# A change to a kernel

A Trainium2 kernel in raw Bass. Each change is traced through the code before it is run; then its result is given, and at the end why.

## The inputs

From the reference program:

~~~python
D_MODEL = 1024
BATCH = 1
SEQ = 256
DEPTH = 2
GRID_W = 64
Q_BLOCK = 128
HEAD_DIM = 64
ROPE_THETA = 10000.0
EPS = 1e-6
NEG_INF = -1e30
A_HEADS = 8
A_KV_HEADS = 2
B_HEADS = 8
B_BRANCHES = ((128, 1), (512, 4), (2048, 16))
NUM_BUCKETS = 32
REL_MAX_DISTANCE = 1024
C_HEADS = 16
C_Q_RANK = 256
C_KV_RANK = 128
C_NOPE_DIM = 64
C_ROPE_DIM = 32
C_V_DIM = 64
D_FF = 4 * D_MODEL
A_Q_W = A_HEADS * HEAD_DIM
A_KV_W = A_KV_HEADS * HEAD_DIM
B_W = B_HEADS * HEAD_DIM
AB_IN_W = A_Q_W + 2 * A_KV_W + 3 * B_W
AB_OUT_IN = A_Q_W + B_W
C_DOWN_W = C_Q_RANK + C_KV_RANK + C_ROPE_DIM
C_QK_DIM = C_NOPE_DIM + C_ROPE_DIM
C_OUT_IN = C_HEADS * C_V_DIM
N_EVEN = (DEPTH + 1) // 2
N_ODD = DEPTH // 2
N_MIXERS = 4
RMS_EPS = 1e-6
D_FF_2 = ((8 * D_MODEL // 3 + 255) // 256) * 256
DA_HEAD_DIM = 64
DA_HEADS = D_MODEL // (2 * DA_HEAD_DIM)
DA_QBLOCK = 128
RT_HEADS = 4
RT_KEY_DIM = D_MODEL // RT_HEADS
RT_VAL_DIM = 2 * RT_KEY_DIM
RT_CHUNK = 128
SG_WIDTH = 3 * D_MODEL
SG_GROUPS = 8
def setup_inputs(seed=0):
    out = dict(first_inputs(seed))
    for name, value in second_inputs(seed + 1).items():
        if name != "x":
            out[name + "_2"] = value
    return out
def setup_inputs(seed=0):
    import zlib
    import numpy as np
    out = dict(_drawn_inputs(seed))
    spreads = {}
    factors = {'norm_mix_g': 4.603,
     'a_q_norm_g': 8.0,
     'a_k_norm_g': 8.0,
     'c_q_norm_g': 8.0,
     'c_kv_norm_g': 4.633,
     'ffn1_norm_2': 3.913,
     'ffn2_norm_2': 5.488,
     'da_q_gain_2': 7.313,
     'da_k_gain_2': 7.709,
     'da_subln_2': 10.739,
     'rt_subln_2': 58.045}
    for name, (base, spread) in spreads.items():
        noise = np.random.default_rng([zlib.crc32(name.encode()), seed]).standard_normal(out[name].shape)
        drawn = base * np.exp(spread * noise) if base else spread * noise
        out[name] = __import__('jax').numpy.asarray(drawn.astype(out[name].dtype))
    for name, factor in factors.items():
        out[name] = (out[name] * factor).astype(out[name].dtype)
    return out
~~~

## The kernel

This version passes the check below. Parts that the changes do not touch are left out, as marked.

~~~python
from contextlib import ExitStack
import math
import numpy as np
import concourse.bass as bass
from concourse import mybir
F32 = mybir.dt.float32
F32R = mybir.dt.float32r
BF16 = mybir.dt.bfloat16
ALU = mybir.AluOpType
ACT = mybir.ActivationFunctionType
AX_X = mybir.AxisListType.X
P = 128
T = 256
TB = T // P
D = 1024
KC = D // P
SLAB = 2048
IN_W = SLAB // KC
# ... lines 19 to 22 left out
WARM = 12
FINAL_Q = 4
HD = 64
A_HEADS, B_HEADS, C_HEADS, DA_HEADS, RT_HEADS = 8, 8, 16, 8, 4
C_NOPE, C_ROPE, C_RANK = 64, 32, 256
C_QK = C_NOPE + C_ROPE
RT_DV = 512
D_FF = 4096
D_FF2 = 2816
NB = 32
BRANCHES = ((128, 1), (512, 4), (2048, 16))
LAM_INIT = 0.8 - 0.6 * math.exp(0.0)
REL = 512
WIN = 384
MLP_G = D_FF // IN_W
SWI_G = D_FF2 // IN_W
# ... lines 39 to 44 left out
FIRST = {}
_n = 0
for _name, _count in STAGES:
    FIRST[_name] = _n
# ... lines 49 to 56 left out
C_ID, C_ONES, C_BLK, C_ROTA, C_ROTC, C_FLIP = (k * P for k in range(6))
# ... lines 58 to 62 left out
G_AQ, G_AK, G_CQ, G_CKV, G_DQ, G_DK, G_SUB, G_RT = 0, 1, 2, 4, 5, 6, 7, 8
G_ALL = G_RT + RT_HEADS * RT_DV // P
def after(static, i, step):
    return static if i is None else i * step + static
def program(nc, weights, x, gains, columns, consts, rel_bias, lam, scratch, out):
    with ExitStack() as ctx:
        def sb(name, shape, dt=F32):
            return ctx.enter_context(nc.sbuf_tensor(name, shape, dt))
        def sem(name):
            return ctx.enter_context(nc.semaphore(name))
# ... lines 73 to 76 left out
        xn = sb("xn", [P, TB * D])
        xh = sb("xh", [P, KC, T], F32R)
        xl = sb("xl", [P, KC, T], F32R)
        hid = sb("hid", [P, 3, 2 * T])
        hidh = sb("hidh", [P, 3, 2, T], F32R)
# ... lines 82 to 84 left out
        mats = sb("mats", [P, 5 * P])
        tabs = sb("tabs", [P, 2048])
        cols = sb("cols", [P, G_ALL])
        zero = sb("zero", [P, 512], BF16)
        eps = sb("eps", [P, 1])
        ssq = sb("ssq", [P, 3])
        table_sb = sb("table_sb", [P, 1])
        std8 = sb("std8", [P, 2, 8])
        rstd8 = sb("rstd8", [P, 2, 8])
# ... lines 94 to 101 left out
        ls = sb("ls", [P, 8])
        ident, ones, blk, rota, rotc = (mats[:, k * P:(k + 1) * P] for k in range(5))
# ... lines 104 to 107 left out
        up = [ctx.enter_context(nc.psum_tensor(f"up{k}", [P, 512], F32)) for k in range(4)]
        accs = ctx.enter_context(nc.psum_tensor("accs", [P, 4, 512], F32))
# ... lines 110 to 113 left out
        x_loaded = sem("x_loaded")
        gain_loaded = sem("gain_loaded")
        mats_loaded = sem("mats_loaded")
# ... lines 117 to 119 left out
        filled = sem("filled")
# ... lines 121 to 132 left out
        def S(name):
            if name not in SEMS:
                SEMS[name] = sem(name)
            return SEMS[name]
        def W(part, n, k, lo, hi, width=IN_W):
            return part[:, n % SPLIT, k * width + lo:k * width + hi]
        def split_high(act, m, i=None):
            act.wait_ge(raw_loaded[m % RAW], after(16 * (m // RAW + 1), i, 16))
            if m >= SPLIT:
                act.wait_ge(slab_used, after(m - SPLIT + 1, i, RAW))
            nc.scalar.copy(whi[:, m % SPLIT, :], raw[:, m % RAW, :]).then_inc(hi_ready, 1)
        def split_low(dve, m, i=None):
            dve.wait_ge(hi_ready, after(m + 1, i, RAW))
            nc.vector.tensor_tensor(wlo[:, m % SPLIT, :], raw[:, m % RAW, :],
                                    whi[:, m % SPLIT, :].bitcast(F32),
                                    ALU.subtract).then_inc(lo_ready, 1)
# ... lines 149 to 167 left out
        def project_out(n, fh, fl, first=False, last=False, blocks=range(TB), halves=range(2)):
# ... lines 169 to 196 left out
        def stay_warm(count):
            for _ in range(count):
                nc.tensor.matmul(up[3][:, :], zero[:, 0:P], zero[:, :], start=True, stop=True)
# ... lines 200 to 222 left out
        def turn_block(pe, q, t):
            for b in (2 * t, 2 * t + 1):
                pe.wait_ge(xn_ready, 3 * q + (1 if t == 0 else b))
                for c in range(4):
                    f = t * D + (4 * (b % 2) + c) * P
                    mm = nc.tensor.transpose(up[b][:, c * P:(c + 1) * P], xn[:, f:f + P], ident)
                mm.then_inc(turned, 1)
# ... lines 230 to 234 left out
        def root_block(act, s, t):
# ... lines 236 to 238 left out
            nc.scalar.activation(std[:, t:t + 1], ssq[:, 2 * t:2 * t + 1], ACT.Sqrt,
                                 bias=half_sum[:, :] if t else eps[:, :],
                                 scale=1.0 / D).then_inc(std_ready, 1)
# ... lines 242 to 247 left out
        def norm_scalar(act, q, s, n):
            nc.scalar.activation(table_sb[:, :], eps[:, :], ACT.Sqrt)
            norms = [s - 1, s] if q == FINAL_Q else [s]
# ... lines 251 to 256 stand in the diff
                if v != norms[0]:
                    square_piece(act, v, 1)
# ... lines 259 to 274 left out
        def take_low(dve, q, t):
            for b in (2 * t, 2 * t + 1):
                dve.wait_ge(xh_ready, 4 * q + b + 1)
                c = 4 * (b % 2)
                nc.vector.tensor_tensor(xl[:, c:c + 4, t * P:(t + 1) * P],
                                        up[b][:, :].rearrange("p (c n) -> p c n", c=4),
                                        xh[:, c:c + 4, t * P:(t + 1) * P].bitcast(F32),
                                        ALU.subtract).then_inc(xl_ready, 1)
        def norm_vector(dve, q, s, n, u=None, factor=1.0):
            def scales(t):
                if q == FINAL_Q:
                    dve.wait_ge(S("final_gain"), 16)
                    scale_block(dve, s - 1, t, h[:, t, :], final_gain, h_ready)
                    if t == 1:
# ... lines 289 to 297 stand in the diff
            half_bias(dve, s - (q == FINAL_Q))
            scales(1)
            take_low(dve, q, 1)
            split_low(dve, n + 1)
# ... lines 302 to 315 left out
        def sum_tokens(dst, squares, heads, first=True, last=True):
            return nc.tensor.matmul(dst, squares, heads, start=first, stop=last)
        def spread(dst, column):
            heads = column.shape[1]
            w = P // heads
            for m in range(heads):
                mm = nc.tensor.matmul(dst[m * w:(m + 1) * w, :], column[:, m:m + 1].broadcast_to([P, w]),
                                      ident, start=True, stop=True)
            return mm
# ... lines 325 to 395 left out
        def feed_vector(dve, name, kind, s, i, per):
# ... lines 397 to 406 left out
            else:
                dve.wait_ge(slab_used, after(n + 1, i, RAW))
# ... lines 409 to 411 left out
            dve.wait_ge(S("feed_hidden_high"), after(FED[name] + g + 1, i, per))
            nc.vector.tensor_tensor(hidl[:, g % per, :, :].rearrange("p a n -> p (a n)"),
# ... lines 414 to 426 stand in the diff
                    if s >= 3:
                        if a["bias"]:
# ... lines 429 to 436 left out
            def turn(u):
# ... lines 438 to 440 left out
                for kb in range(TB):
# ... lines 442 to 454 stand in the diff
                mm.then_inc(S(nm + "_o"), 1)
            for u in range(units + 3):
                if u < units:
# ... lines 458 to 460 left out
                if u >= 3:
                    values(u - 3)
                    if a["sub"] and u % 2 == 0:
# ... lines 464 to 480 stand in the diff
                    for b in range(TB):
                        src = prob[:, slot, b * T:(b + 1) * T] if a["bias"] else sbank(s)[:, b * T:(b + 1) * T]
                        nc.scalar.activation(prob[:, slot, b * T:(b + 1) * T], src, ACT.Exp,
                                             bias=nmx[:, s % 4, b:b + 1], scale=a["scale"],
# ... lines 485 to 490 left out
            for u in range(units + 3):
# ... lines 492 to 495 left out
                if u >= 3 and u % 2 == 0:
# ... lines 497 to 500 left out
                    else:
                        nc.scalar.copy(xh[:, a["chunk"] + c, :], accs[:, c % 2, 0:T]
                                       ).then_inc(S(nm + "_o_high"), 1)
        def sub_scalar(act, a, c):
            nm = a["name"]
# ... lines 506 to 537 stand in the diff
                        if u >= ring:
                            dve.wait_ge(S(nm + "_turned"), u - ring + 1)
                        a["bias"](u, prob[:, slot, :], sbank(s), S(nm + "_biased"))
                        dve.wait_ge(S(nm + "_biased"), s + 1)
                        src = prob[:, slot, :].rearrange("p (b n) -> p b n", b=TB)
                    nc.vector.tensor_reduce(mx[:, s % 4, :], src, AX_X, ALU.max).then_inc(S(nm + "_max"), 1)
                    dve.wait_ge(S(nm + "_max"), s + 1)
                    nc.vector.tensor_scalar(nmx[:, s % 4, :], mx[:, s % 4, :], -a["scale"], None,
                                            ALU.mult).then_inc(S(nm + "_neg_max"), 1)
            def back(u):
                s = u * nm_s
                dve.wait_ge(S(nm + "_exp"), TB * nm_s * (u + 1))
                nc.vector.reciprocal(rden[:, s % 4:s % 4 + nm_s, :], den[:, s % 4:s % 4 + nm_s, :]
                                     ).then_inc(S(nm + "_rden"), 1)
                dve.wait_ge(S(nm + "_rden"), u + 1)
# ... lines 553 to 559 stand in the diff
                                            ALU.mult).then_inc(S(nm + ("_first" if nm_s == 2 else "_probs")), 1)
                if nm_s == 2:
# ... lines 562 to 568 left out
            for u in range(units + 3):
                if u < units:
                    front(u)
                if 1 <= u <= units:
# ... lines 573 to 581 stand in the diff
                                                ALU.subtract).then_inc(S(nm + "_o_low"), 1)
        assert (MLP_G - 1) % 3 == 0
        final_gain = hid[:, 1:3, :].rearrange("p a n -> p (a n)")
        sub_rstd = sb("sub_rstd", [P, 2 * T])[:, :]
        sub_o = sb("sub_o", [P, 2 * T])[:, :]
        def head_out(u):
            return accs[64 * (u % 2):64 * (u % 2) + 64, (u // 2) % 2, 0:T]
        def area(chunk, n):
            return big[:, chunk * T:(chunk + n) * T].rearrange("p (c n) -> p c n", n=T)
        qa, ka, qb, kb_ = area(0, 4), area(4, 1), area(5, 4), area(9, 4)
# ... lines 592 to 598 stand in the diff
            for b in range(TB):
                ins = nc.vector.tensor_tensor(dst[:, b * T:(b + 1) * T], src[:, b * T:(b + 1) * T],
                                              toep[:, u, (1 - b) * P:(1 - b) * P + T], ALU.add)
            ins.then_inc(done, 1)
        def bias_da(u, dst, src, done):
# ... lines 604 to 623 stand in the diff
        qr, kr = area(0, 8), xn[:, :].rearrange("p (c n) -> p c n", n=T)
        vr = big[:, 8 * T:24 * T].rearrange("p (t n) -> p t n", t=TB)
        gr = area(24, 16)
        sq2, rs2, qn2, t2 = (xn[:, k * 512:(k + 1) * 512] for k in range(4))
# ... lines 628 to 681 left out
        def ab_scalar(act):
            for s in range(9):
# ... lines 684 to 689 left out
                if s in (1, 3, 5):
                    j, w = s // 2, width(s // 2)
                    act.wait_ge(S("ab_sum"), j + 1)
                    nc.scalar.activation(std8[:, 0, 0:w // HD], accs[:, 0, 0:w // HD], ACT.Sqrt,
                                         bias=eps[:, :], scale=1.0 / HD).then_inc(S("ab_std"), 1)
        def ab_vector(dve):
            for s in range(9):
                n = n_ab + s
                split_low(dve, n + 2)
                if s in (1, 3, 5):
                    j, w = s // 2, width(s // 2)
# ... lines 701 to 710 stand in the diff
                                              ).then_inc(S("ab_v"), 1)
                if s in (2, 4, 6):
                    j, w = s // 2 - 1, width(s // 2 - 1)
                    dve.wait_ge(S("ab_normed"), j + 1)
                    dst = (qa[:, 2 * j:2 * j + 2, :] if j < 2 else ka[:, :, :])
                    for c in range(w // T):
                        nc.vector.tensor_tensor(dst[:, c, :], qn2[:, c * T:(c + 1) * T], cosA,
                                                ALU.mult).then_inc(S("ab_cos"), 1)
# ... lines 719 to 726 left out
                if s in AB_PLAIN:
                    dve.wait_ge(slab_used, n + 1)
                    if s < 7:
                        at = 2 * (s == 3 or s == 6)
                        dst = (qb if s < 5 else kb_)[:, at:at + 2, :]
                    else:
                        dst = vb[:, :, (s - 7) * IN_W:(s - 6) * IN_W]
                    nc.vector.tensor_copy(dst, up[s % 4][:, :].rearrange("p (c n) -> p c n", c=2)
# ... lines 735 to 753 stand in the diff
                for c in range(4):
                    dve.wait_ge(S("rel_flipped"), 4 * r + c + 1)
                    nc.vector.tensor_copy(toep[:, 4 * r + c, :], up[c][:, 0:WIN]).then_inc(S("rel_taken"), 1)
        heads2 = blk[:, 0:P:HD]
        rel_sb = sb("rel_sb", [NB, B_HEADS])
        hot_sb = sub_rstd[0:NB, :]
        cnt_sb = sub_o[0:B_HEADS, :]
        tab_sb = big[0:B_HEADS, 30 * T:30 * T + REL]
        flip_sb = big[:, 32 * T:32 * T + P]
        n_c = FIRST["c_in"]
        qrot = hid[:, :, :].rearrange("p a n -> p (a n)")
        cqh, cql, ckh, ckl = hidh[:, 0, :, :], hidl[:, 0, :, :], hidh[:, 1, 0, :], hidl[:, 1, 0, :]
# ... lines 766 to 780 stand in the diff
                pe.wait_ge(lo_ready, n + 1)
# ... lines 782 to 814 left out
        def c_scalar(act):
            split_high(act, n_c + 2)
            act.wait_ge(slab_used, n_c + 1)
            nc.scalar.activation(sq2, up[0][:, :], ACT.Square).then_inc(S("c_sq"), 1)
            split_high(act, n_c + 3)
            act.wait_ge(slab_used, n_c + 2)
            nc.scalar.copy(rs2[:, T:2 * T], up[1][:, T:2 * T]).then_inc(S("c_kr"), 1)
# ... lines 822 to 831 stand in the diff
            act.wait_ge(S("c_x"), 2)
            nc.scalar.copy(ckh, sq2[:, 0:T]).then_inc(S("c_xh"), 1)
            for w in range(14):
# ... lines 835 to 849 left out
                elif w < 10:
                    dst, first = (qc, 8 * (w // 3) + 4 * (w % 3)) if w < 6 else (kc, 4 * (w - 6))
# ... lines 852 to 855 left out
                else:
                    t, hf = (w - 10) // 2, (w - 10) % 2
                    nc.scalar.copy(vc[:, t, hf * 512:hf * 512 + 512], bank[:, :]).then_inc(S("c_taken"), 1)
        def c_vector(dve):
# ... lines 860 to 881 stand in the diff
            dve.wait_ge(S("c_kr"), 1)
            nc.vector.tensor_tensor(sub_o[:, 0:T], rs2[:, T:2 * T], cosC, ALU.mult).then_inc(S("c_kmul"), 1)
            nc.vector.tensor_tensor(sub_o[:, T:2 * T], accs[:, 2, 0:T], sinC, ALU.mult).then_inc(S("c_kmul"), 1)
# ... lines 885 to 906 left out
        BANKS6 = [up[k][:, :] for k in range(4)] + [accs[:, k, :] for k in (2, 3)]
        DA_JOB = {0: 0, 1: 1, 3: 2, 4: 3}
# ... lines 909 to 937 left out
        def da_scalar(act):
            with act.Fori(0, 2) as i:
                for j in range(6):
                    n = n_d + j
                    split_high(act, n + 2, i)
                    if j - 1 in DA_JOB:
                        b = DA_JOB[j - 1]
                        act.wait_ge(S("da_sum"), after(b + 1, i, 4))
                        nc.scalar.activation(std8[:, b % 2, :], accs[:, b % 2, 0:8], ACT.Sqrt,
                                             bias=eps[:, :], scale=1.0 / HD).then_inc(S("da_std"), 1)
                    if j in DA_JOB:
                        b = DA_JOB[j]
                        act.wait_ge(slab_used, after(n + 1, i, RAW))
                        nc.scalar.activation(xn[:, (b % 2) * 512:(b % 2 + 1) * 512], BANKS6[j], ACT.Square
                                             ).then_inc(S("da_sq"), 1)
        def da_vector(dve):
            dve.sem_inc(S("da_free"), 6)
            with dve.Fori(0, 2) as i:
                for j in range(6):
                    n = n_d + j
# ... lines 958 to 972 stand in the diff
                        for t in range(TB):
# ... lines 974 to 976 left out
                        ins.then_inc(S("da_free"), 1)
# ... lines 978 to 1091 left out
        def ret_scalar(act):
            for u in range(RT_HEADS):
# ... lines 1094 to 1100 left out
                nc.scalar.activation(std8[:, u % 2, 0:TB], up[u % 2][:, 0:TB], ACT.Sqrt, bias=eps[:, :],
                                     scale=1.0 / RT_DV).then_inc(S("r_std"), 1)
# ... lines 1103 to 1112 left out
        def ret_vector(dve):
# ... lines 1114 to 1121 left out
            for u in range(RT_HEADS):
                if u + 1 < RT_HEADS:
                    decayed(u + 1)
# ... lines 1125 to 1136 stand in the diff
                dve.wait_ge(S("r_normed"), 4 * (u + 1))
                for c in range(2):
# ... lines 1139 to 1149 left out
                if u + 1 < RT_HEADS:
                    split_low(dve, n_ro + 2 * u + 2)
# ... lines 1152 to 1163 stand in the diff
                split_high(act, FIRST[name] + s + 2)
        def out_vector(dve, name):
            for s in range(2):
                split_low(dve, FIRST[name] + s + 2)
# ... lines 1168 to 1174 stand in the diff
            with sp.Fori(0, turns) as i:
                for j in range(RAW):
                    sp.wait_ge(lo_ready, i * RAW + (j + 1))
                    sp.dma_start(raw[:, j, :], weights[bass.ds(i * RAW + (RAW + j), 1), :, :].rearrange(
                        "a p n -> p (a n)")).then_inc(raw_loaded[j], 16)
            for n in range((turns + 1) * RAW, SLABS):
                sp.wait_ge(lo_ready, n - RAW + 1)
# ... lines 1182 to 1187 left out
        def _(pool):
            nc.gpsimd.memset(zero[:, :], 0.0).then_inc(filled, 1)
            nc.gpsimd.memset(eps[:, :], EPS).then_inc(filled, 1)
            pool.dma_start(gain[:, :], gains[0:1, :].broadcast_to([P, D])).then_inc(gain_loaded, 16)
            pool.dma_start(cols[:, :], columns).then_inc(cols_loaded, 16)
            pool.dma_start(lamb[:, :], lam.broadcast_to([P, 4 * HD])).then_inc(lam_loaded, 16)
            pool.wait_ge(S("rel_sum"), 1)
# ... lines 1195 to 1204 stand in the diff
                pool.dma_start(gain[:, :], gains[s:s + 1, :].broadcast_to([P, D])).then_inc(gain_loaded, 16)
                if q == 2:
# ... lines 1207 to 1213 left out
                if q == 6:
                    pool.wait_ge(S("d_biased"), 2 * DA_HEADS)
# ... lines 1216 to 1231 stand in the diff
            attend_scalar(act, att_b)
            out_scalar(act, "ab_out")
            norm_scalar(act, 1, 1, FIRST["mlp0"])
# ... lines 1235 to 1241 left out
            norm_scalar(act, FINAL_Q, 5, FIRST["swi0"])
            run_feed(act, "swi0", "swi", feed_scalar)
            norm_scalar(act, 5, 6, FIRST["da_in"])
# ... lines 1245 to 1250 stand in the diff
            norm_scalar(act, 7, 8, FIRST["swi2"])
            run_feed(act, "swi2", "swi", feed_scalar)
            norm_scalar(act, 8, 9, FIRST["rt_in"])
            rt_scalar(act)
            ret_scalar(act)
            norm_scalar(act, 9, 10, FIRST["swi3"])
# ... lines 1257 to 1265 stand in the diff
            toeplitz_vector(dve)
            attend_vector(dve, att_a)
# ... lines 1268 to 1279 left out
            norm_vector(dve, 5, 6, FIRST["da_in"], 4, 0.5)
            da_vector(dve)
# ... lines 1282 to 1287 stand in the diff
            norm_vector(dve, 7, 8, FIRST["swi2"], 6, 0.5)
            run_feed(dve, "swi2", "swi", feed_vector)
# ... lines 1290 to 1294 left out
            for p in range(len(PIECES)):
# ... lines 1296 to 1305 stand in the diff
            toeplitz_tensor(pe)
            attend_tensor(pe, att_a)
# ... lines 1308 to 1317 left out
            run_feed_tensor(pe, "swi0", "swi", FINAL_Q, 5)
# ... lines 1319 to 1324 stand in the diff
            rt_tensor(pe)
# ... lines 1326 to 1353 left out
    count = sum((np.abs(rel) <= w // (2 * d) * d) & (rel % d == 0) for w, d in BRANCHES)
# ... lines 1355 to 1451 left out
~~~

## The check

Each version is built for the chip and then run in the instruction-level simulator with its race detector on. The run must end, and the outputs must be finite and agree with the reference within bounds. A version can fail by a data race, a semaphore race, a deadlock, NaN or inf, wrong values, a read of memory that it has not written, or a refusal by the build. The simulator fills memory that was never written with NaN and refuses most reads of bytes that still belong to an earlier tile. The race detector takes semaphore waits and drains, with what follows from them, as order. Queue order serves between TensorE's matmuls and transposes, except in the row-tile case below; on another engine it does not order a compute instruction's write after an earlier compute instruction's read, whatever the distance. It also counts as data races, when nothing orders them, two engines on one PSUM bank and 32-partition quadrant, reads included; two matmuls from different row tiles of one tiling mode into one bank and quadrant; and two Pool instructions in which different Q7 cores both read or both write the same 16 partitions, the cores being counted from each operand's start partition. A wait on an engine's compute instruction covers its earlier compute instructions. Most reads of SBUF or PSUM bytes last written under another tensor's name are refused, padding included.

## Change 1, to the kernel above

~~~diff
--- before.py
+++ after.py
@@ -251,6 +251,8 @@
             for v in norms:
                 square_piece(act, v, 0)
                 root_block(act, v, 0)
+            if q == 0:
+                split_high(act, n)
             take_high(act, q, 0)
             square_piece(act, norms[0], 1)
             for v in norms:
@@ -289,9 +291,12 @@
                         half_bias(dve, s)
                 dve.wait_ge(gain_loaded, 16 * (q + 1))
                 scale_block(dve, s, t, xn[:, t * D:(t + 1) * D], gain[:, :], xn_ready)
-            split_low(dve, n)
+            if q > 0:
+                split_low(dve, n)
             add_piece(dve, u, 0, n, factor)
             scales(0)
+            if q == 0:
+                split_low(dve, n)
             add_piece(dve, u, 1, n, factor)
             take_low(dve, q, 0)
             add_piece(dve, u, 2, n, factor)
@@ -414,13 +419,13 @@
                                     hid[:, g % per, :],
                                     hidh[:, g % per, :, :].rearrange("p a n -> p (a n)").bitcast(F32),
                                     ALU.subtract).then_inc(S("feed_hidden_low"), 1)
-        prob = xn[:, :].rearrange("p (s n) -> p s n", n=TB * T)
-        PROBS = 4
+        prob4 = xn[:, :].rearrange("p (s n) -> p s n", n=TB * T)
         def sbank(s):
             return (up[0][:, :], up[1][:, :], accs[:, 3, :])[s % 3]
         def attend_tensor(pe, a):
-            nm, nm_s, units = a["name"], a["maps"], a["units"]
-            ring = PROBS // nm_s
+            nm, nm_s, units, prob = a["name"], a["maps"], a["units"], a["prob"]
+            slots = prob.shape[1]
+            ring = slots // nm_s
             def scores(u):
                 for m in range(nm_s):
                     s = u * nm_s + m
@@ -442,13 +447,13 @@
                     for b in range(TB):
                         mm = nc.tensor.transpose(
                             up[2 + u % 2][:, kb * T + b * P:kb * T + (b + 1) * P],
-                            prob[:, u * nm_s % PROBS, b * T + kb * P:b * T + (kb + 1) * P], ident)
+                            prob[:, u * nm_s % slots, b * T + kb * P:b * T + (kb + 1) * P], ident)
                 mm.then_inc(S(nm + "_turned"), 1)
             def values(u):
                 pe.wait_ge(S(nm + "_turned_copy"), u + 1)
                 c = u // 2
                 if c >= 2 and u % 2 == 0:
-                    pe.wait_ge(S(nm + "_o_low"), c - 1)
+                    pe.wait_ge(S(nm + ("_kept" if a["sub"] else "_o_low")), c - 1)
                 for kb in range(TB):
                     mm = nc.tensor.matmul(a["o"](u), a["v"](u, kb), hid[:, u % 2, kb * T:(kb + 1) * T],
                                           start=kb == 0, stop=kb == TB - 1)
@@ -464,17 +469,23 @@
                         sub_sum(pe, a, (u - 3) // 2)
         def sub_sum(pe, a, c):
             pe.wait_ge(S(a["name"] + "_sq"), c + 1)
-            if c >= 1:
-                pe.wait_ge(S(a["name"] + "_sub_std"), c)
-            nc.tensor.matmul(accs[:, 2, :], ones, hid[:, 2, :],
-                             start=True, stop=True).then_inc(S(a["name"] + "_sub_sum"), 1)
+            for m in range(4):
+                mm = sum_tokens(accs[:, 2, 4 * c + m:4 * c + m + 1], hid[:, 2, m * P:(m + 1) * P], ones[:, 0:1])
+            mm.then_inc(S(a["name"] + "_sub_sum"), 1)
+        def sub_tensor(pe):
+            pe.wait_ge(S("d_sub_rstd"), 1)
+            for c in range(4):
+                for m in range(4):
+                    mm = spread(up[c][:, m * P:(m + 1) * P], rstd16[:, 4 * c + m:4 * c + m + 1])
+                mm.then_inc(S("d_sub_spread"), 1)
         def attend_scalar(act, a):
-            nm, nm_s, units = a["name"], a["maps"], a["units"]
-            ring = PROBS // nm_s
+            nm, nm_s, units, prob = a["name"], a["maps"], a["units"], a["prob"]
+            slots = prob.shape[1]
+            ring = slots // nm_s
             def exps(u):
                 for m in range(nm_s):
                     s = u * nm_s + m
-                    slot = s % PROBS
+                    slot = s % slots
                     act.wait_ge(S(nm + "_neg_max"), s + 1)
                     if not a["bias"] and u >= ring:
                         act.wait_ge(S(nm + "_turned"), u - ring + 1)
@@ -506,32 +517,37 @@
             if c >= 1:
                 act.wait_ge(S(nm + "_sub_sum"), c)
             nc.scalar.activation(hid[:, 2, :], accs[:, c % 2, :], ACT.Square).then_inc(S(nm + "_sq"), 1)
-            act.wait_ge(S(nm + "_sub_sum"), c + 1)
-            if c >= 1:
-                act.wait_ge(S(nm + "_o_low"), c)
-            nc.scalar.activation(sub_rstd, accs[:, 2, :], ACT.Sqrt, bias=eps[:, :],
-                                 scale=1.0 / P).then_inc(S(nm + "_sub_std"), 1)
-            act.wait_ge(S(nm + "_sub_o"), c + 1)
-            nc.scalar.copy(xh[:, 2 * c:2 * c + 2, :].rearrange("p a n -> p (a n)"), sub_o
-                           ).then_inc(S(nm + "_o_high"), 1)
-        def sub_vector(dve, a, c):
-            nm = a["name"]
-            dve.wait_ge(S(nm + "_sub_std"), c + 1)
-            nc.vector.reciprocal(sub_rstd, sub_rstd).then_inc(S(nm + "_sub_rstd"), 1)
-            dve.wait_ge(S(nm + "_sub_rstd"), c + 1)
-            nc.vector.scalar_tensor_tensor(sub_o, accs[:, c % 2, :], ls[:, 4:5], sub_rstd,
-                                           ALU.mult, ALU.mult).then_inc(S(nm + "_sub_o"), 1)
-            dve.wait_ge(S(nm + "_o_high"), c + 1)
-            nc.vector.tensor_tensor(xl[:, 2 * c:2 * c + 2, :].rearrange("p a n -> p (a n)"), sub_o,
-                                    xh[:, 2 * c:2 * c + 2, :].rearrange("p a n -> p (a n)").bitcast(F32),
-                                    ALU.subtract).then_inc(S(nm + "_o_low"), 1)
+            nc.scalar.copy(kept[:, c, :], accs[:, c % 2, :]).then_inc(S(nm + "_kept"), 1)
+        std16, rstd16 = (v[:, :, :].rearrange("p a n -> p (a n)") for v in (std8, rstd8))
+        kept = prob4
+        def sub_root(act):
+            act.wait_ge(S("d_sub_sum"), 4)
+            nc.scalar.activation(std16, accs[:, 2, 0:16], ACT.Sqrt, bias=eps[:, :],
+                                 scale=1.0 / P).then_inc(S("d_sub_std"), 1)
+            for c in range(4):
+                act.wait_ge(S("d_sub_o"), c + 1)
+                nc.scalar.copy(xh[:, 2 * c:2 * c + 2, :].rearrange("p a n -> p (a n)"), kept[:, c, :]
+                               ).then_inc(S("d_o_high"), 1)
+        def sub_vector(dve):
+            dve.wait_ge(S("d_sub_std"), 1)
+            nc.vector.reciprocal(rstd16, std16).then_inc(S("d_sub_rstd"), 1)
+            dve.wait_ge(S("d_kept"), 4)
+            for c in range(4):
+                dve.wait_ge(S("d_sub_spread"), c + 1)
+                nc.vector.scalar_tensor_tensor(kept[:, c, :], kept[:, c, :], ls[:, 4:5], up[c][:, :],
+                                               ALU.mult, ALU.mult).then_inc(S("d_sub_o"), 1)
+                dve.wait_ge(S("d_o_high"), c + 1)
+                nc.vector.tensor_tensor(xl[:, 2 * c:2 * c + 2, :].rearrange("p a n -> p (a n)"), kept[:, c, :],
+                                        xh[:, 2 * c:2 * c + 2, :].rearrange("p a n -> p (a n)").bitcast(F32),
+                                        ALU.subtract).then_inc(S("d_o_low"), 1)
         def attend_vector(dve, a):
-            nm, nm_s, units = a["name"], a["maps"], a["units"]
-            ring = PROBS // nm_s
+            nm, nm_s, units, prob = a["name"], a["maps"], a["units"], a["prob"]
+            slots = prob.shape[1]
+            ring = slots // nm_s
             def front(u):
                 for m in range(nm_s):
                     s = u * nm_s + m
-                    slot = s % PROBS
+                    slot = s % slots
                     dve.wait_ge(S(nm + "_scores"), s + 1)
                     src = sbank(s).rearrange("p (b n) -> p b n", b=TB)
                     if a["bias"]:
@@ -553,7 +569,7 @@
                 if nm_s == 2:
                     nc.vector.tensor_scalar(rlam[:, u % 2, :], rden[:, s % 4 + 1, :], ls[:, 3:4], None,
                                             ALU.mult).then_inc(S(nm + "_rlam"), 1)
-                p0 = s % PROBS
+                p0 = s % slots
                 for b in range(TB):
                     pb = prob[:, p0, b * T:(b + 1) * T]
                     nc.vector.tensor_scalar(pb, pb, rden[:, s % 4, b:b + 1], None,
@@ -573,9 +589,7 @@
                     back(u - 1)
                 if u >= 3 and u % 2 == 0:
                     c = (u - 3) // 2
-                    if a["sub"]:
-                        sub_vector(dve, a, c)
-                    else:
+                    if not a["sub"]:
                         dve.wait_ge(S(nm + "_o_high"), c + 1)
                         nc.vector.tensor_tensor(xl[:, a["chunk"] + c, :], accs[:, c % 2, 0:T],
                                                 xh[:, a["chunk"] + c, :].bitcast(F32),
@@ -592,7 +606,8 @@
         va = big[:, 13 * T:14 * T].rearrange("p (t n) -> p t n", t=TB)
         vb = big[:, 14 * T:18 * T].rearrange("p (t n) -> p t n", t=TB)
         toep = big[:, 18 * T:18 * T + B_HEADS * WIN].rearrange("p (h n) -> p h n", h=B_HEADS)
-        toep_rev = hid[:, :, :].rearrange("p a n -> p (a n)")[:, 0:4 * WIN]
+        toep_rev = [hid[:, :, :].rearrange("p a n -> p (a n)")[:, 0:4 * WIN],
+                    hidh[:, :, :, :].rearrange("p s a n -> p (s a n)")[:, 0:4 * WIN].bitcast(F32)]
         def half(u):
             return slice(64 * (u % 2), 64 * (u % 2) + 64)
         def bias_b(u, dst, src, done):
@@ -604,20 +619,20 @@
             slope = 2.0 ** (-8.0 * (u + 1) / DA_HEADS)
             nc.vector.scalar_tensor_tensor(dst, dist, slope * 8.0, src[:, :], ALU.mult,
                                            ALU.add).then_inc(done, 1)
-        att_a = dict(name="a", maps=1, units=A_HEADS, bias=None, scale=HD ** -0.5, chunk=0, sub=False,
+        att_a = dict(name="a", maps=1, prob=prob4, units=A_HEADS, bias=None, scale=HD ** -0.5, chunk=0, sub=False,
                      qk=lambda u, m: (qa[half(u), u // 2, :], ka[half(u), 0, :]),
                      v=lambda u, kb: va[:, kb, 64 * (u % 2):64 * (u % 2) + 64], o=head_out)
-        att_b = dict(name="b", maps=1, units=B_HEADS, bias=bias_b, scale=HD ** -0.5, chunk=4, sub=False,
+        att_b = dict(name="b", maps=1, prob=prob4, units=B_HEADS, bias=bias_b, scale=HD ** -0.5, chunk=4, sub=False,
                      qk=lambda u, m: (qb[half(u), u // 2, :], kb_[half(u), u // 2, :]),
                      v=lambda u, kb: vb[:, kb, 64 * u:64 * u + 64], o=head_out)
         qc, kc = area(0, 16), area(16, 16)
         vc = big[:, 32 * T:40 * T].rearrange("p (t n) -> p t n", t=TB)
-        att_c = dict(name="c", maps=1, units=C_HEADS, bias=None, scale=C_QK ** -0.5, chunk=0, sub=False,
+        att_c = dict(name="c", maps=1, prob=prob4, units=C_HEADS, bias=None, scale=C_QK ** -0.5, chunk=0, sub=False,
                      qk=lambda u, m: (qc[0:C_QK, u, :], kc[0:C_QK, u, :]),
                      v=lambda u, kb: vc[:, kb, 64 * u:64 * u + 64], o=head_out)
         qd, kd = area(0, 8), area(8, 8)
         vd = big[:, 16 * T:24 * T].rearrange("p (t n) -> p t n", t=TB)
-        att_d = dict(name="d", maps=2, units=DA_HEADS, bias=bias_da, scale=HD ** -0.5, chunk=0, sub=True,
+        att_d = dict(name="d", maps=2, prob=area(24, 16).rearrange("p (s a) n -> p s (a n)", a=2), units=DA_HEADS, bias=bias_da, scale=HD ** -0.5, chunk=0, sub=True,
                      qk=lambda u, m: (qd[half(m), u, :], kd[half(m), u, :]),
                      v=lambda u, kb: vd[:, kb, P * u:P * u + P],
                      o=lambda u: accs[:, (u // 2) % 2, (u % 2) * T:(u % 2 + 1) * T])
@@ -701,10 +716,8 @@
                     dve.wait_ge(S("ab_std"), j + 1)
                     nc.vector.reciprocal(rstd8[:, 0, 0:w // HD], std8[:, 0, 0:w // HD]).then_inc(S("ab_rstd"), 1)
                     dve.wait_ge(S("ab_spread"), j + 1)
-                    nc.vector.tensor_copy(rs2[:, 0:w], accs[:, 0, 0:w]).then_inc(S("ab_root"), 1)
-                    dve.wait_ge(S("ab_root"), j + 1)
                     g = cols[:, G_AQ:G_AQ + 1] if j < 2 else cols[:, G_AK:G_AK + 1]
-                    nc.vector.scalar_tensor_tensor(qn2[:, 0:w], up[(s - 1) % 4][:, 0:w], g, rs2[:, 0:w],
+                    nc.vector.scalar_tensor_tensor(qn2[:, 0:w], up[(s - 1) % 4][:, 0:w], g, accs[:, 0, 0:w],
                                                    ALU.mult, ALU.mult).then_inc(S("ab_normed"), 1)
                     if j == 2:
                         nc.vector.tensor_copy(va[:, :, :].rearrange("p t n -> p (t n)"), up[0][:, T:2 * T]
@@ -735,19 +748,20 @@
                                           ).then_inc(S("ab_plain"), 1)
         def table_tensor(pe):
             pe.wait_ge(S("rel_loaded"), 48)
-            nc.tensor.matmul(up[0][0:B_HEADS, :], rel_sb[:, :], hot_sb[:, :], start=True,
+            nc.tensor.matmul(accs[0:B_HEADS, 3, :], rel_sb[:, :], hot_sb[:, :], start=True,
                              stop=True).then_inc(S("rel_table"), 1)
         def toeplitz_tensor(pe):
+            pe.wait_ge(S("flip_loaded"), 16)
             for r in range(2):
                 pe.wait_ge(S("rel_read"), 16 * (r + 1))
                 for c in range(4):
-                    mm = nc.tensor.matmul(up[c][:, 0:WIN], flip_sb, toep_rev[:, c * WIN:(c + 1) * WIN],
+                    mm = nc.tensor.matmul(up[c][:, 0:WIN], flip_sb, toep_rev[r][:, c * WIN:(c + 1) * WIN],
                                           start=True, stop=True)
                     mm.then_inc(S("rel_flipped"), 1)
                 pe.wait_ge(S("rel_taken"), 4 * (r + 1))
         def table_vector(dve):
             dve.wait_ge(S("rel_table"), 1)
-            nc.vector.scalar_tensor_tensor(tab_sb[:, :], up[0][0:B_HEADS, :], 8.0, cnt_sb[:, :],
+            nc.vector.scalar_tensor_tensor(tab_sb[:, :], accs[0:B_HEADS, 3, :], 8.0, cnt_sb[:, :],
                                            ALU.mult, ALU.add).then_inc(S("rel_sum"), 1)
         def toeplitz_vector(dve):
             for r in range(2):
@@ -766,15 +780,22 @@
         def c_tensor(pe):
             first_slabs(pe, n_c, 2)
             pe.wait_ge(S("c_sq"), 1)
-            for c in range(2):
-                mm = nc.tensor.matmul(accs[:, 0, 0:T], ones, sq2[:, c * T:(c + 1) * T], start=c == 0,
-                                      stop=c == 1)
+            for t in range(TB):
+                for c in range(2):
+                    mm = sum_tokens(accs[:, 0, t:t + 1], sq2[:, c * T + t * P:c * T + (t + 1) * P],
+                                    ones[:, 0:1], c == 0, c == 1)
             mm.then_inc(S("c_sum"), 1)
             pe.wait_ge(S("c_sq"), 2)
-            nc.tensor.matmul(accs[:, 1, 0:T], ones, rs2[:, 0:T], start=True, stop=True
-                             ).then_inc(S("c_sum"), 1)
+            for t in range(TB):
+                mm = sum_tokens(accs[:, 1, t:t + 1], rs2[:, t * P:(t + 1) * P], ones[:, 0:1])
+            mm.then_inc(S("c_sum"), 1)
             nc.tensor.matmul(accs[:, 2, 0:T], rotc, rs2[:, T:2 * T], start=True, stop=True
                              ).then_inc(S("c_krot"), 1)
+            for v in range(2):
+                pe.wait_ge(S("c_rstd"), v + 1)
+                for t in range(TB):
+                    mm = spread(accs[:, v, t * P:(t + 1) * P], rstd8[:, v, t:t + 1])
+                mm.then_inc(S("c_spread"), 1)
             pe.wait_ge(S("c_xl"), 2)
             for s in range(2):
                 n = n_c + 2 + s
@@ -822,10 +843,10 @@
             act.wait_ge(S("c_kr"), 1)
             nc.scalar.activation(rs2[:, 0:T], up[1][:, 0:T], ACT.Square).then_inc(S("c_sq"), 1)
             act.wait_ge(S("c_sum"), 1)
-            nc.scalar.activation(qn2[:, 0:T], accs[:, 0, 0:T], ACT.Sqrt, bias=eps[:, :],
+            nc.scalar.activation(std8[:, 0, 0:TB], accs[:, 0, 0:TB], ACT.Sqrt, bias=eps[:, :],
                                  scale=1.0 / C_RANK).then_inc(S("c_std"), 1)
             act.wait_ge(S("c_sum"), 2)
-            nc.scalar.activation(qn2[:, T:2 * T], accs[:, 1, 0:T], ACT.Sqrt, bias=eps[:, :],
+            nc.scalar.activation(std8[:, 1, 0:TB], accs[:, 1, 0:TB], ACT.Sqrt, bias=eps[:, :],
                                  scale=1.0 / P).then_inc(S("c_std"), 1)
             act.wait_ge(S("c_x"), 1)
             nc.scalar.copy(cqh.rearrange("p a n -> p (a n)"), t2).then_inc(S("c_xh"), 1)
@@ -860,22 +881,22 @@
             split_low(dve, n_c + 2)
             split_low(dve, n_c + 3)
             dve.wait_ge(S("c_std"), 1)
-            nc.vector.reciprocal(qn2[:, 0:T], qn2[:, 0:T]).then_inc(S("c_rstd"), 1)
-            dve.wait_ge(S("c_rstd"), 1)
+            nc.vector.reciprocal(rstd8[:, 0, 0:TB], std8[:, 0, 0:TB]).then_inc(S("c_rstd"), 1)
+            dve.wait_ge(S("c_std"), 2)
+            nc.vector.reciprocal(rstd8[:, 1, 0:TB], std8[:, 1, 0:TB]).then_inc(S("c_rstd"), 1)
+            dve.wait_ge(S("c_spread"), 1)
             for c in range(2):
                 ins = nc.vector.scalar_tensor_tensor(t2[:, c * T:(c + 1) * T], up[0][:, c * T:(c + 1) * T],
-                                                     cols[:, G_CQ + c:G_CQ + c + 1], qn2[:, 0:T],
+                                                     cols[:, G_CQ + c:G_CQ + c + 1], accs[:, 0, 0:T],
                                                      ALU.mult, ALU.mult)
             ins.then_inc(S("c_x"), 1)
             dve.wait_ge(S("c_xh"), 1)
             nc.vector.tensor_tensor(cql.rearrange("p a n -> p (a n)"), t2,
                                     cqh.rearrange("p a n -> p (a n)").bitcast(F32),
                                     ALU.subtract).then_inc(S("c_xl"), 1)
-            dve.wait_ge(S("c_std"), 2)
-            nc.vector.reciprocal(qn2[:, T:2 * T], qn2[:, T:2 * T]).then_inc(S("c_rstd"), 1)
-            dve.wait_ge(S("c_rstd"), 2)
+            dve.wait_ge(S("c_spread"), 2)
             nc.vector.scalar_tensor_tensor(sq2[:, 0:T], up[1][:, 0:T], cols[:, G_CKV:G_CKV + 1],
-                                           qn2[:, T:2 * T], ALU.mult, ALU.mult).then_inc(S("c_x"), 1)
+                                           accs[:, 1, 0:T], ALU.mult, ALU.mult).then_inc(S("c_x"), 1)
             dve.wait_ge(S("c_xh"), 2)
             nc.vector.tensor_tensor(ckl, sq2[:, 0:T], ckh.bitcast(F32), ALU.subtract).then_inc(S("c_xl"), 1)
             dve.wait_ge(S("c_krot"), 1)
@@ -958,15 +979,12 @@
                     split_low(dve, n + 2, i)
                     if j - 1 in DA_JOB:
                         b = DA_JOB[j - 1]
-                        rs = xn[:, 1024 + (b % 2) * 512:1536 + (b % 2) * 512]
                         dve.wait_ge(S("da_std"), after(b + 1, i, 4))
                         nc.vector.reciprocal(rstd8[:, b % 2, :], std8[:, b % 2, :]).then_inc(S("da_rstd"), 1)
                         dve.wait_ge(S("da_spread"), after(b + 1, i, 4))
-                        nc.vector.tensor_copy(rs, accs[:, b % 2, :]).then_inc(S("da_root"), 1)
-                        dve.wait_ge(S("da_root"), after(b + 1, i, 4))
                         dst = big[:, bass.ds(i * (4 * T) + (2 * (b // 2) + 8 * (b % 2)) * T, 2 * T)]
                         g = cols[:, G_DQ + b % 2:G_DQ + b % 2 + 1]
-                        nc.vector.scalar_tensor_tensor(dst, BANKS6[j - 1], g, rs, ALU.mult, ALU.mult
+                        nc.vector.scalar_tensor_tensor(dst, BANKS6[j - 1], g, accs[:, b % 2, :], ALU.mult, ALU.mult
                                                        ).then_inc(S("da_free"), 1)
                     if j % 3 == 2:
                         dve.wait_ge(slab_used, after(n + 1, i, RAW))
@@ -1125,12 +1143,10 @@
                 dve.wait_ge(S("r_std"), u + 1)
                 nc.vector.reciprocal(rstd8[:, u % 2, 0:TB], std8[:, u % 2, 0:TB]).then_inc(S("r_rstd"), 1)
                 dve.wait_ge(S("r_spread"), u + 1)
-                nc.vector.tensor_copy(hid[:, 2, T:2 * T], up[u % 2][:, T:2 * T]).then_inc(S("r_root"), 1)
-                dve.wait_ge(S("r_root"), u + 1)
                 for c in range(4):
                     nc.vector.scalar_tensor_tensor(
                         sqr[c // 2][:, (c % 2) * T:(c % 2 + 1) * T], up[2 + c // 2][:, (c % 2) * T:(c % 2 + 1) * T],
-                        cols[:, G_RT + 4 * u + c:G_RT + 4 * u + c + 1], hid[:, 2, T:2 * T], ALU.mult,
+                        cols[:, G_RT + 4 * u + c:G_RT + 4 * u + c + 1], up[u % 2][:, T:2 * T], ALU.mult,
                         ALU.mult).then_inc(S("r_normed"), 1)
                 if u >= 1:
                     split_low(dve, n_ro + 2 * u + 1)
@@ -1152,12 +1168,17 @@
         def features(c):
             return (lambda k: xh[:, c + k, :]), (lambda k: xl[:, c + k, :])
         def out_tensor(pe, name, done, count, q):
-            for d, c in zip(done, count):
-                pe.wait_ge(S(d), c)
+            if done[0] != "d_o_low":
+                for d, c in zip(done, count):
+                    pe.wait_ge(S(d), c)
             for s in range(2):
                 n = FIRST[name] + s
                 pe.wait_ge(lo_ready, n + 1)
+                if done[0] == "d_o_low":
+                    pe.wait_ge(S("d_o_low"), s + 1)
                 project_out(n, *features(2 * s), first=s == 0).then_inc(slab_used, 1)
+            if done[0] == "d_o_low":
+                pe.wait_ge(S("d_o_low"), 4)
             last_slabs(pe, FIRST[name] + 2, features(4), features(6), q)
         def out_scalar(act, name):
             for s in range(3):
@@ -1168,7 +1189,8 @@
         block = ctx.enter_context(nc.Block())
         @block.sync
         def _(sp):
-            sp.dma_start(h[:, :, :], x[0].rearrange("(t p) n -> p t n", p=P)).then_inc(x_loaded, 16)
+            for t in range(TB):
+                sp.dma_start(h[:, t, :], x[0, t * P:(t + 1) * P, :]).then_inc(x_loaded, 16)
             for n in range(RAW):
                 sp.dma_start(raw[:, n, :], weights[n]).then_inc(raw_loaded[n], 16)
             turns = SLABS // RAW - 1
@@ -1195,10 +1217,8 @@
             pool.dma_start(scratch[:, :], tab_sb[:, :]).then_inc(S("rel_stored"), 16)
             pool.wait_ge(S("rel_stored"), 16)
             for r in range(2):
-                if r:
-                    pool.wait_ge(S("rel_flipped"), 4)
                 src = bass.AP(scratch.tensor, 4 * r * REL, [[1, P], [REL, 4], [1, WIN]])
-                pool.dma_start(toep_rev.rearrange("p (h n) -> p h n", h=4), src).then_inc(S("rel_read"), 16)
+                pool.dma_start(toep_rev[r].rearrange("p (h n) -> p h n", h=4), src).then_inc(S("rel_read"), 16)
             for q in range(1, 10):
                 pool.wait_ge(xn_ready, 3 * q)
                 s = q if q < FINAL_Q else q + 1
@@ -1216,16 +1236,15 @@
                     pool.dma_start(tabs[:, :], consts[:, C_DEC:C_ALL]).then_inc(S("decay_loaded"), 16)
         @block.scalar
         def _(act):
+            act.dma_start(mats[:, :], consts[:, 0:5 * P]).then_inc(mats_loaded, 16)
             act.dma_start(rel_sb[:, :], rel_bias).then_inc(S("rel_loaded"), 16)
             act.dma_start(hot_sb, consts[0:NB, C_HOT:C_HOT + REL]).then_inc(S("rel_loaded"), 16)
             act.dma_start(cnt_sb, consts[0:B_HEADS, C_CNT:C_CNT + REL]).then_inc(S("rel_loaded"), 16)
-            act.dma_start(mats[:, :], consts[:, 0:5 * P]).then_inc(mats_loaded, 16)
-            act.dma_start(flip_sb[:, :], consts[:, C_FLIP:C_FLIP + P]).then_inc(mats_loaded, 16)
+            act.dma_start(flip_sb[:, :], consts[:, C_FLIP:C_FLIP + P]).then_inc(S("flip_loaded"), 16)
             act.dma_start(tabs[:, 0:C_DEC - C_TAB], consts[:, C_TAB:C_DEC]).then_inc(tabs_loaded, 16)
             act.wait_ge(filled, 2)
-            act.wait_ge(x_loaded, 16)
+            act.wait_ge(x_loaded, 16 * TB)
             act.sem_inc(h_ready, len(PIECES))
-            split_high(act, 0)
             norm_scalar(act, 0, 0, FIRST["ab_in"])
             ab_scalar(act)
             attend_scalar(act, att_a)
@@ -1245,6 +1264,7 @@
             da_scalar(act)
             lambda_scalar(act)
             attend_scalar(act, att_d)
+            sub_root(act)
             out_scalar(act, "da_out")
             norm_scalar(act, 6, 7, FIRST["swi1"])
             run_feed(act, "swi1", "swi", feed_scalar)
@@ -1257,9 +1277,9 @@
             run_feed(act, "swi3", "swi", feed_scalar)
         @block.vector
         def _(dve):
+            norm_vector(dve, 0, 0, FIRST["ab_in"])
             dve.wait_ge(S("rel_loaded"), 48)
             table_vector(dve)
-            norm_vector(dve, 0, 0, FIRST["ab_in"])
             dve.wait_ge(cols_loaded, 16)
             dve.wait_ge(tabs_loaded, 16)
             ab_vector(dve)
@@ -1282,6 +1302,7 @@
             lambda_vector(dve)
             dve.wait_ge(S("lam_step"), 3)
             attend_vector(dve, att_d)
+            sub_vector(dve)
             out_vector(dve, "da_out")
             norm_vector(dve, 6, 7, FIRST["swi1"], 5)
             run_feed(dve, "swi1", "swi", feed_vector)
@@ -1296,10 +1317,11 @@
                 add_piece(dve, 9, p, SLABS, 0.5)
         @block.tensor
         def _(pe):
+            pe.wait_ge(filled, 1)
+            stay_warm(WARM)
+            pe.wait_ge(mats_loaded, 16)
+            turn_block(pe, 0, 0)
             table_tensor(pe)
-            pe.wait_ge(mats_loaded, 32)
-            pe.wait_ge(filled, 1)
-            turn_block(pe, 0, 0)
             ab_tensor(pe)
             pe.wait_ge(S("ab_plain"), 6)
             pe.wait_ge(S("ab_roped"), 3)
@@ -1319,6 +1341,7 @@
             da_tensor(pe)
             pe.wait_ge(S("da_free"), 18)
             attend_tensor(pe, att_d)
+            sub_tensor(pe)
             out_tensor(pe, "da_out", ["d_o_low"], [4], 6)
             run_feed_tensor(pe, "swi1", "swi", 6, 7)
             run_feed_tensor(pe, "swi2", "swi", 7, 8)
~~~

### Trace

1. The diff, hunk by hunk.
   - `norm_scalar`/`norm_vector`: for q == 0 the split of slab 0 moves later. Touches `whi`, `wlo`, `hi_ready`, `lo_ready`.
   - Attention: `prob` becomes a per-attention view with `slots` and `ring`. `d` now waits on `_kept`.
   - `sub_sum`, `sub_tensor`, `sub_scalar`, `sub_root`, `sub_vector`: sub-norm sums go to `accs` bank 2 columns, with `std16`/`rstd16`, `kept` (xn) and spreads into `up[c]`.
   - `toep_rev`: becomes two buffers, hid and hidh.
   - `att_*`: `d` gets prob in `big` chunks 24 to 39.
   - ab, da, ret: the PSUM-to-SBUF copy of the spread root is removed.
   - Table: `up[0]` becomes `accs` bank 3, with a new wait on `flip_loaded`.
   - c: sums per token, `rstd8`, spreads into `accs` banks 0 and 1.
   - `out_tensor`: staged waits on `d_o_low`.
   - Queues: x is loaded in two DMAs, the pool loses a wait on `rel_flipped`, mats is loaded first, and the table work moves behind the first norm.

2. Moved splits. Does anything cycle? Scalar runs `square_piece`, `root_block`, `split_high(act, 0)`, then `take_high`. Vector runs `scales(0)` and then `split_low(dve, 0)`, which waits for `hi_ready` 1. `split_high` needs only `raw_loaded[0]` 16, and its `slab_used` wait is skipped at m = 0. `root_block` comes before it, so `std_ready` is not held back. No cycle.

3. Ring of `d`. `prob` is `area(24, 16)` seen as 8 slots of 512, so ring = 8 // 2 = 4. qd, kd and vd end at chunk 24, so the regions are disjoint. `nmx`, `den` and `rden` still have four slots. At u = 2, s = 4 rewrites `nmx` slot 0, last read by the exps of unit 0. Before `front(2)`, Vector has run `back(0)`, whose wait is `d_exp >= 4`, so those reads are finished. For `den`, the exps of unit 2 wait on `neg_max` 5, which comes after `back(0)`. For `rden`, `back(2)` waits for exps of unit 2, and those followed `front(2)`. A middle trip (u = 5) has the same shape. The last unit, u = 7, reuses prob slots 6 and 7 and waits for `d_turned` 4. The longer ring leaves the small tiles ordered.

4. Sub-norm. The Scalar trips u = 4, 6, 8, 10 give c = 0..3. Column 4c + m is at most 15, which matches `std16` of 2 × 8. Each `sum_tokens` is a whole group, so clearing the bank's bits destroys no earlier column's data. Does `values` overwrite `accs[:, c % 2]` too soon? At c = 2 it waits for `d_kept` 1, a copy issued after the Square, so both reads are covered. `sub_tensor` waits for `d_sub_rstd`, which follows `std16` on Scalar and all of Vector's attention, so the old reads of `up` are over. `kept` lives in xn, which `d` no longer uses for prob.

5. `out_tensor` for `da_out`: slab s uses chunks 2s and 2s+1, written by c = s, and waits for `d_o_low` s + 1. The last wait is 4, with four increments in all. The output banks of `project_out` are left out. If they were `up`, Vector's later reads of `up[2]` would matter; nothing printed says so.

6. Loads. `x_loaded` receives 2 × 16 and the only printed wait is 32, the full total. `mats_loaded` receives 16 and is awaited at 16. `flip_loaded` is its own semaphore. `rel_loaded` totals 48 and is awaited at 48. These waits name the whole sum, so mixed increments do no harm.

7. Table. `table_tensor` writes `accs` bank 3 on partitions 0 to 7 and `table_vector` reads it after `rel_table`. `turn_block(pe, 0, 0)` uses `up[0]` and `up[1]`, so the move avoids them. The pool needs `rel_sum`, which now follows the first norm. That norm needs gain 0, which the pool issued beforehand, so there is no cycle.

8. The two `toep_rev` reads. hidh holds 3 × 2 × 256 = 1536 floats, exactly 4 × 384, so the space is right. Order is a different matter. The pool now runs, with no wait between them:
   r = 0: DMA into `toep_rev[0]`, `rel_read` += 16
   r = 1: DMA into `toep_rev[1]`, `rel_read` += 16
   TensorE does `pe.wait_ge(S("rel_read"), 16 * (r + 1))`, so at r = 0 it waits for 16. Can only the first DMA meet that? Before, `pool.wait_ge(S("rel_flipped"), 4)` held the second DMA back until TensorE had passed the wait of 16. Now both may be in flight on one semaphore. The Trainium skill's page "DMA: Bandwidth & Descriptors" says that up to 16 engines post their increments independently, and that a wait can pass on a later DMA's early completions while the earlier one has not landed. Issue order on the pool queue does not help. For example, 12 increments from the first and 4 from the second meet the wait, and `toep_rev[0]` is then read partly stale.
   Does anything else order them? `pe.wait_ge(S("flip_loaded"), 16)` concerns `flip_sb` only, and `rel_taken` comes after the matmuls. Nothing closes this. A wait of 16 can be met by different increments, and the read of `toep_rev[0]` hangs on it.

9. Removed root copies. In ab, `scalar_tensor_tensor(qn2, up[(s - 1) % 4], g, accs[:, 0, 0:w], ...)` now takes two tensor inputs from PSUM. The same holds in da (`BANKS6` and `accs`), in ret (`up[2 + c // 2]` and `up[u % 2]`), and in c (`up[0]` and `accs[:, 0]`). Is it legal? The Trainium skill's page "PSUM — Partial Sum Buffer" allows a VectorE instruction one PSUM tensor input; trn2 reads a second as zeros and reports no error. On silicon the normed q and k would be zero. That is a second real fault. It would show as a refusal if the builder checks it, or as wrong values only when outputs are compared. The page gives no compile error for it.

10. c sums. `accs[:, 0, t]` holds a closed two-matmul group for each t, t outer, so clearing bits at t = 1 leaves column 0's data. The spreads into banks 0 and 1 wait for `c_rstd` 1 and 2, which follow `c_std`, so Scalar has read the sums. The reciprocals write separate halves of `rstd8`. Order holds here.

11. Weighing. The double PSUM operand is wrong on the chip, but it surfaces as values at the end unless the build objects. The shared `rel_read` wait is met during the run, in the Toeplitz step, and the detector judges exactly this kind of wait. The forecast is a semaphore race at `rel_read` 16, with a build refusal over the two PSUM inputs as the main alternative.

Verdict before the run: it fails with a semaphore race (chance of passing: 14 in 100).

### Result

The version was refused by the build.

~~~text
AssertionError: scalar_tensor_tensor: in0 and in1 cannot both be in PSUM; an instruction reads at most one non-scalar input from PSUM (copy one to SBUF first)
  line 1473, in kernel: program(nc, *args, scratch, out)
  line 1278, in program: @block.vector
  line 1285, in _: ab_vector(dve)
  line 720, in ab_vector: nc.vector.scalar_tensor_tensor(qn2[:, 0:w], up[(s - 1) % 4][:, 0:w], g, accs[:, 0, 0:w],
~~~

## Trying a fix

Step 9 found it: line 720 in `ab_vector` passes `up[(s - 1) % 4]` as `in0` and `accs[:, 0, 0:w]` as `in1`. Its da, ret and c twins also need an SBUF copy. Step 8's shared `rel_read` gets one semaphore per read.

~~~diff
--- before.py
+++ after.py
@@ -717,6 +717,8 @@
                     nc.vector.reciprocal(rstd8[:, 0, 0:w // HD], std8[:, 0, 0:w // HD]).then_inc(S("ab_rstd"), 1)
                     dve.wait_ge(S("ab_spread"), j + 1)
+                    nc.vector.tensor_copy(rs2[:, 0:w], accs[:, 0, 0:w]).then_inc(S("ab_root"), 1)
+                    dve.wait_ge(S("ab_root"), j + 1)
                     g = cols[:, G_AQ:G_AQ + 1] if j < 2 else cols[:, G_AK:G_AK + 1]
-                    nc.vector.scalar_tensor_tensor(qn2[:, 0:w], up[(s - 1) % 4][:, 0:w], g, accs[:, 0, 0:w],
+                    nc.vector.scalar_tensor_tensor(qn2[:, 0:w], up[(s - 1) % 4][:, 0:w], g, rs2[:, 0:w],
                                                    ALU.mult, ALU.mult).then_inc(S("ab_normed"), 1)
                     if j == 2:
@@ -754,5 +756,5 @@
             pe.wait_ge(S("flip_loaded"), 16)
             for r in range(2):
-                pe.wait_ge(S("rel_read"), 16 * (r + 1))
+                pe.wait_ge(S(f"rel_read{r}"), 16)
                 for c in range(4):
                     mm = nc.tensor.matmul(up[c][:, 0:WIN], flip_sb, toep_rev[r][:, c * WIN:(c + 1) * WIN],
@@ -886,7 +888,9 @@
             nc.vector.reciprocal(rstd8[:, 1, 0:TB], std8[:, 1, 0:TB]).then_inc(S("c_rstd"), 1)
             dve.wait_ge(S("c_spread"), 1)
+            nc.vector.tensor_copy(qn2[:, 0:T], accs[:, 0, 0:T]).then_inc(S("c_root"), 1)
+            dve.wait_ge(S("c_root"), 1)
             for c in range(2):
                 ins = nc.vector.scalar_tensor_tensor(t2[:, c * T:(c + 1) * T], up[0][:, c * T:(c + 1) * T],
-                                                     cols[:, G_CQ + c:G_CQ + c + 1], accs[:, 0, 0:T],
+                                                     cols[:, G_CQ + c:G_CQ + c + 1], qn2[:, 0:T],
                                                      ALU.mult, ALU.mult)
             ins.then_inc(S("c_x"), 1)
@@ -896,6 +900,8 @@
                                     ALU.subtract).then_inc(S("c_xl"), 1)
             dve.wait_ge(S("c_spread"), 2)
+            nc.vector.tensor_copy(qn2[:, T:2 * T], accs[:, 1, 0:T]).then_inc(S("c_root"), 1)
+            dve.wait_ge(S("c_root"), 2)
             nc.vector.scalar_tensor_tensor(sq2[:, 0:T], up[1][:, 0:T], cols[:, G_CKV:G_CKV + 1],
-                                           accs[:, 1, 0:T], ALU.mult, ALU.mult).then_inc(S("c_x"), 1)
+                                           qn2[:, T:2 * T], ALU.mult, ALU.mult).then_inc(S("c_x"), 1)
             dve.wait_ge(S("c_xh"), 2)
             nc.vector.tensor_tensor(ckl, sq2[:, 0:T], ckh.bitcast(F32), ALU.subtract).then_inc(S("c_xl"), 1)
@@ -983,7 +989,10 @@
                         nc.vector.reciprocal(rstd8[:, b % 2, :], std8[:, b % 2, :]).then_inc(S("da_rstd"), 1)
                         dve.wait_ge(S("da_spread"), after(b + 1, i, 4))
+                        rs = xn[:, 1024 + (b % 2) * 512:1536 + (b % 2) * 512]
+                        nc.vector.tensor_copy(rs, accs[:, b % 2, :]).then_inc(S("da_root"), 1)
+                        dve.wait_ge(S("da_root"), after(b + 1, i, 4))
                         dst = big[:, bass.ds(i * (4 * T) + (2 * (b // 2) + 8 * (b % 2)) * T, 2 * T)]
                         g = cols[:, G_DQ + b % 2:G_DQ + b % 2 + 1]
-                        nc.vector.scalar_tensor_tensor(dst, BANKS6[j - 1], g, accs[:, b % 2, :], ALU.mult, ALU.mult
+                        nc.vector.scalar_tensor_tensor(dst, BANKS6[j - 1], g, rs, ALU.mult, ALU.mult
                                                        ).then_inc(S("da_free"), 1)
                     if j % 3 == 2:
@@ -1144,8 +1153,10 @@
                 nc.vector.reciprocal(rstd8[:, u % 2, 0:TB], std8[:, u % 2, 0:TB]).then_inc(S("r_rstd"), 1)
                 dve.wait_ge(S("r_spread"), u + 1)
+                nc.vector.tensor_copy(hid[:, 2, T:2 * T], up[u % 2][:, T:2 * T]).then_inc(S("r_root"), 1)
+                dve.wait_ge(S("r_root"), u + 1)
                 for c in range(4):
                     nc.vector.scalar_tensor_tensor(
                         sqr[c // 2][:, (c % 2) * T:(c % 2 + 1) * T], up[2 + c // 2][:, (c % 2) * T:(c % 2 + 1) * T],
-                        cols[:, G_RT + 4 * u + c:G_RT + 4 * u + c + 1], up[u % 2][:, T:2 * T], ALU.mult,
+                        cols[:, G_RT + 4 * u + c:G_RT + 4 * u + c + 1], hid[:, 2, T:2 * T], ALU.mult,
                         ALU.mult).then_inc(S("r_normed"), 1)
                 if u >= 1:
@@ -1219,5 +1230,5 @@
             for r in range(2):
                 src = bass.AP(scratch.tensor, 4 * r * REL, [[1, P], [REL, 4], [1, WIN]])
-                pool.dma_start(toep_rev[r].rearrange("p (h n) -> p h n", h=4), src).then_inc(S("rel_read"), 16)
+                pool.dma_start(toep_rev[r].rearrange("p (h n) -> p h n", h=4), src).then_inc(S(f"rel_read{r}"), 16)
             for q in range(1, 10):
                 pool.wait_ge(xn_ready, 3 * q)
~~~

Every patched normalising instruction now reads one PSUM tensor and one SBUF copy, each copy awaited before use. In c, `qn2` is free: its earlier readers precede `c_spread`. Each `rel_read` wait counts one DMA alone. Two more semaphores than the failing version's scheme, beside the restored ones, should fit. The remaining risk lies in the staged `out_tensor`, whose `project_out` banks are left out, and in TensorE code that the refused build never reached. Chance of passing: 73 in 100.

The patched version passed the check.

The run confirms that the patched version builds and passes the check; it was not run on a chip. The patch cures the fault. It gives up the removal of the root copies in ab, da and ret, and gives c two copies with waits. The split of `rel_read` was not tested alone, so its need is not proven.

## Why change 1 failed

A VectorE instruction may take one tensor input from PSUM; a per-partition scalar such as `g` does not count. The builder asserts this rule, and the Trainium skill's page "PSUM — Partial Sum Buffer" gives the same limit. Before the change an SBUF operand protected each multiply: `rs2` in ab, `rs` in da, `hid[:, 2, T:2 * T]` in ret, and in c `qn2`, where Scalar's `Sqrt` output was inverted in place.

On a chip. The build refuses this version, so no program exists and nothing reaches a chip.

The trace in hindsight. Step 9 found the right lines and the right rule, but closed with "The page gives no compile error for it" and left the builder's answer open. Step 11 then ranked the semaphore race of step 8 first because it "is met during the run". A build check comes before any run, and step 11 itself named the refusal as the main alternative. The sign in the printed code was that ab, da and ret each paid for a copy of the spread root and a wait on it before the multiply.

Step 8's argument holds by the order of the waits: the second DMA's increments come neither after TensorE's wait of 16 nor after the increments which that wait counts. But the refused version never ran, and the patched version gives each DMA its own semaphore, so no run shows the race or refutes it.

To carry over. When a change makes a VectorE instruction read a tensor from PSUM, whether by removing a copy or by moving an operand there, count that instruction's tensor inputs in PSUM; if there are two, rank the build's refusal above any fault that needs a run.
